# A change to a kernel

A Trainium2 kernel in Tile. Each change is traced through the code before it is run; then its result is given, and at the end why.

## The inputs

From the reference program:

~~~python
D_MODEL = 1024
BATCH = 1
SEQ = 512
DEPTH = 2
RET_HEADS = 4
RET_DK = 128
RET_DV = 128
FOX_HEADS = 8
FOX_DH = 64
D_FF = 2816
CHUNK = 128
Q_BLOCK = 128
ROPE_BASE = 10000.0
EPS = 1e-6
RET_QK = RET_HEADS * RET_DK
RET_V = RET_HEADS * RET_DV
FOX_W = FOX_HEADS * FOX_DH
IN_SPLITS = (RET_QK, RET_QK, RET_V, RET_V, FOX_W, FOX_W, FOX_W, FOX_HEADS, D_MODEL, D_MODEL)
IN_COLS = sum(IN_SPLITS)
kernel_name = "hybrid_retention_forgetting_attention_macaron"
_drawn_inputs = setup_inputs
def setup_inputs(seed: int = 0) -> dict:
    key = jax.random.key(seed)
    ks = jax.random.split(key, 16)
    f32 = jnp.float32
    def nrm(k, shape, fan_in):
        return jax.random.normal(k, shape, f32) * (fan_in ** -0.5)
    def gain(k, shape):
        return 1.0 + 0.02 * jax.random.normal(k, shape, f32)
    return {
        "x": jax.random.normal(ks[0], (BATCH, SEQ, D_MODEL), f32),
        "norm_ffn1": gain(ks[1], (DEPTH, D_MODEL)),
        "w_ffn1_in": nrm(ks[2], (DEPTH, D_MODEL, 2 * D_FF), D_MODEL),
        "w_ffn1_out": nrm(ks[3], (DEPTH, D_FF, D_MODEL), D_FF),
        "norm_mix": gain(ks[4], (DEPTH, D_MODEL)),
        "w_in": nrm(ks[5], (DEPTH, D_MODEL, IN_COLS), D_MODEL),
        "b_forget": jax.random.uniform(ks[6], (DEPTH, FOX_HEADS), f32, minval=1.0, maxval=4.0),
        "ret_norm": gain(ks[7], (DEPTH, RET_V)),
        "w_o_ret": nrm(ks[8], (DEPTH, RET_V, D_MODEL), RET_V),
        "w_o_fox": nrm(ks[9], (DEPTH, FOX_W, D_MODEL), FOX_W),
        "w_out": nrm(ks[10], (DEPTH, D_MODEL, D_MODEL), D_MODEL),
        "norm_ffn2": gain(ks[11], (DEPTH, D_MODEL)),
        "w_ffn2_in": nrm(ks[12], (DEPTH, D_MODEL, 2 * D_FF), D_MODEL),
        "w_ffn2_out": nrm(ks[13], (DEPTH, D_FF, D_MODEL), D_FF),
        "norm_final": gain(ks[14], (D_MODEL,)),
    }
def setup_inputs(seed=0):
    import zlib
    import numpy as np
    out = dict(_drawn_inputs(seed))
    spreads = {}
    factors = {'norm_ffn1': 3.833,
     'norm_mix': 2.747,
     'ret_norm': 6.456,
     'norm_ffn2': 5.226,
     'norm_final': 2.872}
    for name, (base, spread) in spreads.items():
        noise = np.random.default_rng([zlib.crc32(name.encode()), seed]).standard_normal(out[name].shape)
        drawn = base * np.exp(spread * noise) if base else spread * noise
        out[name] = __import__('jax').numpy.asarray(drawn.astype(out[name].dtype))
    for name, factor in factors.items():
        out[name] = (out[name] * factor).astype(out[name].dtype)
    return out
~~~

## The kernel

This version passes the check below. Parts that the changes do not touch are left out, as marked.

~~~python
from contextlib import ExitStack
import concourse.bass as bass
from concourse import mybir
from concourse._compat import with_exitstack
F32 = mybir.dt.float32
FR = mybir.dt.float32r
AF = mybir.ActivationFunctionType
ALU = mybir.AluOpType
AX = mybir.AxisListType
PSUM = bass.MemoryType.PSUM
DRAM = bass.MemoryType.DRAM
P = 128
T = 512
D = 1024
KD = D // P
TB = T // P
DEPTH = 2
DFF = 2816
NFF = DFF // P
FF_PARTS = (((0, 4), (4, 4)), ((8, 4), (12, 4)), ((16, 2), (18, 4)))
FF_FIRST = (((2, 4),), ((6, 4), (10, 4)), ((14, 4), (18, 4)))
FF_PAIRED = (((0, 4), (4, 2)), ((6, 4), (10, 4)), ((14, 4), (18, 4)))
RH = 4
FH = 8
FD = 64
EPS = 1e-6
NEG = -1e30
C_RQ, C_RK, C_RV, C_RG = 0, 512, 1024, 1536
C_FQ, C_FK, C_FV, C_FF = 2048, 2560, 3072, 3584
C_GR, C_GF = 3592, 4616
SLOTS = {
    "x": 8, "g": 6, "r": 3, "a": 8, "p": 3, "t": 5,
}
PAIRS = {"xh": 8, "v": 4, "o": 4, "y": 4, "qk": 4}
WB = 3
@with_exitstack
def trunk(
    ctx: ExitStack,
    tc,
    x,
    norm_ffn1,
    w_ffn1_in,
    w_ffn1_out,
    norm_mix,
    w_in,
    b_forget,
    ret_norm,
    w_o_ret,
    w_o_fox,
    w_out,
    norm_ffn2,
    w_ffn2_in,
# ... lines 53 to 60 left out
):
    nc = tc.nc
    V, S, G, PE = nc.vector, nc.scalar, nc.gpsimd, nc.tensor
    const = ctx.enter_context(tc.tile_pool(name="const", bufs=1))
    wp = ctx.enter_context(tc.tile_pool(name="wp", bufs=1))
    sp = ctx.enter_context(tc.tile_pool(name="sp", bufs=1))
    tp = ctx.enter_context(tc.tile_pool(name="tp", bufs=2))
    dp = ctx.enter_context(tc.tile_pool(name="dp", bufs=2, space=DRAM))
    ps = ctx.enter_context(tc.tile_pool(name="ps", bufs=1, space=PSUM))
    def st(tag, name, dt=F32):
        return sp.tile([P, T], dt, tag=tag, bufs=SLOTS[tag], name=name)
    def st2(tag, name, dt=FR):
        return sp.tile([P, 2 * T], dt, tag=tag, bufs=PAIRS[tag], name=name)
    def hl(tag, name):
        t = st2(tag, name)
        return t[:, 0:T], t[:, T:2 * T]
    def wide(name, dt=F32):
        return sp.tile([P, 10 * P], dt, tag="wide", bufs=3, name=name)
    def small(shape, name, dt=F32, bufs=2):
        return tp.tile(shape, dt, tag=name, bufs=bufs, name=name)
    def pst(tag, bufs, name):
        return ps.tile([P, T], F32, tag=tag, bufs=bufs, name=name)
    def acc(name, other=False):
        return pst("lg", 2, name) if other else pst("acc", 3, name)
    def load(dst, src):
        nc.sync.dma_start(dst, src)
    ident = const.tile([P, P], F32, name="ident")
    load(ident, c_ident)
    NV = 6 * KD + DEPTH * 4
    gcol = const.tile([P, P], F32, name="gcol")
    ncol = const.tile([P, P], F32, name="ncol")
    ones = const.tile([P, 1], F32, name="ones")
    G.memset(ones, 1.0)
    mhalf = const.tile([P, TB], F32, name="mhalf")
    G.memset(mhalf, -0.5)
    mask = const.tile([P, P], F32, name="mask")
    def gain(n, l, m):
        c = (n * DEPTH + l) * KD + m
        return gcol[:, c:c + 1]
    def ngain(n, l, m):
        c = (n * DEPTH + l) * KD + m
        return ncol[:, c:c + 1]
    def rgain(l, h):
        c = 6 * KD + l * 4 + h
        return gcol[:, c:c + 1]
    def gains(a, b, parts):
        gvec = st("t", "gvec")[:, 0:P]
        G.memset(gvec, 0.0)
        for r, v in parts:
            v = v.rearrange("l (m p) -> (l m) p", p=P)
            load(gvec[r:r + v.shape[0]], v)
        o = pst("pt", 2, "gT")
        PE.transpose(o[:, 0:P], gvec, ident)
        V.tensor_copy(gcol[:, a:b], o[:, a:b])
        V.tensor_scalar(
            out=ncol[:, a:b], in0=o[:, a:b], scalar1=-1.0, scalar2=None, op0=ALU.mult
        )
    def rest_of_constants():
        gains(DEPTH * KD, NV, (
            (DEPTH * KD, norm_mix), (2 * DEPTH * KD, norm_ffn2), (6 * KD, ret_norm),
        ))
        load(mask, c_mask)
    xs = [st("x", f"x{m}") for m in range(KD)]
    xH, xL = [None] * KD, [None] * KD
    sqa = [None, None]
    def split(src, hi, lo, lo_eng=None):
        S.copy(hi, src)
        (lo_eng or V).tensor_tensor(out=lo, in0=src, in1=hi.bitcast(F32), op=ALU.subtract)
    def rows(w, r0, r1, c0, c1):
        return w[r0:r1, c0:c1].rearrange("(k p) c -> p k c", p=P)
    def halves(nm, dims, idx):
        n = dims[0] * dims[1]
        res = []
        for i, a in enumerate(idx):
            h = wp.tile([P, 1024], FR, tag="wH", bufs=WB, name=f"wH_{nm}{i}")
            lo = wp.tile([P, 1024], FR, tag="wL", bufs=WB, name=f"wL_{nm}{i}")
            h3, l3 = (
                x[:, 0:n].rearrange("p (k c) -> p k c", k=dims[0]) for x in (h, lo)
            )
            split(a, h3, l3)
            res.append((h3, l3))
        return res
    def staged(nm, parts, nk, nc_):
        w = wp.tile([P, 2048], F32, tag="wst", bufs=2, name=f"wst_{nm}")
        w = w[:, 0:nk * nc_].rearrange("p (k c) -> p k c", k=nk)
        for ks, cs, src in parts:
            load(w[:, ks, cs], src)
        return w
    ALL = slice(None)
    last_mm = [None]
    def pair(nm, parts, nk=KD):
        w = staged(nm, parts, nk, 2 * P)
        return halves(nm, (nk, P), [w[:, :, j * P:(j + 1) * P] for j in range(2)])
    def cols2(w, c, r0=0, r1=D):
        return [(ALL, ALL, rows(w, r0, r1, c, c + 2 * P))]
    def mm3(o, wh, wl, mh, ml, first, last):
        PE.matmul(o, wh, mh, start=first, stop=False)
        PE.matmul(o, wh, ml, start=False, stop=False)
        PE.matmul(o, wl, mh, start=False, stop=last)
    def proj(o, w, mvH, mvL, k0=0, nk=KD, first=True, last=True):
        h, lo = w
        for k in range(nk):
            mm3(
                o, h[:, k0 + k], lo[:, k0 + k], mvH[k], mvL[k],
                first and k == 0, last and k == nk - 1,
            )
    def proj_tok(o, b, w, k0, nk, last_k, mvH, mvL):
        h, lo = w
        bs = slice(b * P, (b + 1) * P)
        for k in range(nk):
            kk = k0 + k
            PE.matmul(o, mvH[kk][:, bs], h[:, k], start=kk == 0, stop=False)
            PE.matmul(o, mvH[kk][:, bs], lo[:, k], start=False, stop=False)
            last_mm[0] = PE.matmul(
                o, mvL[kk][:, bs], h[:, k], start=False, stop=kk == last_k
            ).ins
    def square(src, i):
        sq = st("r" if i < 2 else "t", "sq")
        S.activation(sq, src, AF.Square)
        if i < 2:
            sqa[i] = sq
        else:
            G.dma_start(sqa[i % 2], sq, accum_op=ALU.add)
        if i == KD - 1:
            V.tensor_tensor(out=sqa[0], in0=sqa[0], in1=sqa[1], op=ALU.add)
    def prep(n, l, m):
        g = gain(n, l, m)
        src = xs[m]
        xH[m], xL[m] = hl("xh", f"xh{m}")
        S.activation(xH[m], src, AF.Copy, scale=g)
        V.scalar_tensor_tensor(
            out=xL[m], in0=src, scalar=g, in1=xH[m].bitcast(F32),
            op0=ALU.mult, op1=ALU.subtract,
        )
        square(src, m)
    forms = {}
    FORM_TAGS = ("y",) * 2 + ("xh",) * 8 + ("o",) * 4
    FIRST_TAGS = ("y",) * 2 + ("o",) * 4 + ("v",) * 4 + ("qk",) * 4
    tags = [None]
    def scaled(h, lo, src, g):
        S.activation(h, src, AF.Copy, scale=g)
        V.scalar_tensor_tensor(
            out=lo, in0=src, scalar=g, in1=h.bitcast(F32), op0=ALU.mult, op1=ALU.subtract
        )
    def prep_forms(n, l, k):
        prep_blocks(n, l, k)
        prep_sums(n, l, k)
        square(xs[k], 2 * k)
        square(xs[k + 4], 2 * k + 1)
    def prep_blocks(n, l, k, first=False):
        if k == 0:
            tags[0] = iter(FIRST_TAGS if first else FORM_TAGS)
            forms.clear()
        x1, x2 = xs[k], xs[k + 4]
        H2 = T // 2
        b2 = st2(next(tags[0]), f"b2_{k}")
        scaled(b2[:, 0:T], b2[:, T:2 * T], x2, gain(n, l, k + 4))
        if k % 2 == 0:
            forms["n1", k // 2] = st2(next(tags[0]), f"n1_{k}")
        n1 = forms["n1", k // 2][:, (k % 2) * T:(k % 2 + 1) * T]
        scaled(n1[:, 0:H2], n1[:, H2:T], x1[:, 0:H2], ngain(n, l, k))
        for q in range(2):
            def at(t, c):
                return t[:, c + q * P:c + (q + 1) * P]
            forms["b21", k, q] = at(b2, 0), at(b2, T)
            forms["b22", k, q] = at(b2, H2), at(b2, T + H2)
            forms["n11", k, q] = at(n1, 0), at(n1, H2)
    def prep_sums(n, l, k):
        x1, x2 = xs[k], xs[k + 4]
        H2 = T // 2
        b1 = st("t", "b1")
        S.activation(b1, x1, AF.Copy, scale=gain(n, l, k))
        mt = wide("mt")[:, 0:2 * T]
        m1, m2, m3, m4 = (mt[:, i * H2:(i + 1) * H2] for i in range(4))
        V.tensor_tensor(out=m1, in0=b1[:, 0:H2], in1=b1[:, H2:T], op=ALU.subtract)
        V.scalar_tensor_tensor(
            out=m2, in0=x2[:, H2:T], scalar=gain(n, l, k + 4), in1=m1, op0=ALU.mult, op1=ALU.add
        )
        V.scalar_tensor_tensor(
            out=m3, in0=x2[:, H2:T], scalar=ngain(n, l, k + 4), in1=b1[:, H2:T],
            op0=ALU.mult, op1=ALU.add,
        )
        V.scalar_tensor_tensor(
            out=m4, in0=x2[:, 0:H2], scalar=gain(n, l, k + 4), in1=m2,
            op0=ALU.mult, op1=ALU.subtract,
        )
        mh, ml = st2(next(tags[0]), f"mh{k}"), st2(next(tags[0]), f"ml{k}")
        split(mt, mh, ml)
        for q in range(2):
            def at(t, c):
                return t[:, c + q * P:c + (q + 1) * P]
            for i in range(4):
                forms[f"m{i + 1}", k, q] = at(mh, i * H2), at(ml, i * H2)
    def to_dram(cols, n, nm):
        o = pst("pt", 2, f"{nm}T")
        PE.transpose(o[0:n, 0:P], cols, ident)
        sb = small([P, P], "rowsT")
        V.tensor_copy(sb[0:n], o[0:n, 0:P])
        d = dp.tile([n, P], F32, tag=f"d{n}", name=f"{nm}_d")
        load(d, sb[0:n])
        return d
    def bcast(row, tag, nm):
        t = st(tag, nm)
        load(t, row.to_broadcast([P, T]))
        return t
    def flat(d):
        return d.rearrange("(o b) t -> o (b t)", o=1)
    def rstd(src, count, nm, tag="pt", bufs=2):
        o = pst(tag, bufs, f"{nm}s")
        for b in range(TB):
            PE.matmul(o[:, b:b + 1], src[:, b * P:(b + 1) * P], ones, start=True, stop=True)
        return rpow(o[:, 0:TB], count, nm)
    def rpow(sums, count, nm):
        n = sums.shape[1]
        ms, r = small([P, n], f"ms{nm}"), small([P, n], f"rs{nm}")
        V.tensor_scalar(
            out=ms, in0=sums, scalar1=1.0 / count, scalar2=EPS, op0=ALU.mult, op1=ALU.add
        )
        G.tensor_tensor(out=r, in0=ms, in1=mhalf[:, 0:n], op=ALU.pow)
        return r
    def stats():
        rtok = rstd(sqa[0], D, "x")
        return rtok, bcast(flat(to_dram(rtok, TB, "r")), "r", "R")
    U_TAGS = ("g",) * 3 + ("p",) + ("a",) * 4
    places = {}
    def new_places(tags):
        places.update(zip(("A12", "A11", "S1", "S3", "A22", "free"), ("wst", "wst") + tags))
    def next_places():
        p = dict(places)
        places.update({
            "A12": p["free"], "A11": p["S1"], "S1": p["S3"], "S3": p["A11"], "A22": p["A12"],
            "free": p["A22"],
        })
    def wtile(w, i):
        tag = w if i % 4 else "y"
        pool, bufs = (wp, WB) if i % 4 else (sp, PAIRS["y"])
        return pool.tile([P, 1024], FR, tag=tag, bufs=bufs, name=f"{w}_{i}")
    ring = [0]
    def ffn_group(w, f, n, todo, rtok, aside):
        cw = n * P
        nk = 1024 // cw
        nh = 4 // nk
        ca, cb = f * P, DFF + f * P
        def v3(t):
            return t.rearrange("p (k c) -> p k c", k=nk)
        def place(nm, tag=None):
            tag = tag or places[nm]
            nm = f"{nm}_{f}"
            if tag == "wst":
                t = wp.tile([P, 2048], F32, tag="wst", bufs=2, name=f"wst_{nm}")
                return [t[:, s * 1024:(s + 1) * 1024] for s in range(nh)]
            if tag == "a":
                return [st("a", f"{nm}_{s}") for s in range(2 * nh)]
            return [st2(tag, f"{nm}_{s}", F32) for s in range(nh)]
        def piece(ts, r, c, s):
            n = 4 // len(ts)
            return (
                ts[s].rearrange("p (k c) -> p k c", k=n),
                rows(w, r + s * n * P, r + (s + 1) * n * P, c, c + cw),
            )
        def plain(ts, r, c):
            for s, t in enumerate(ts):
                load(*piece(ts, r, c, s))
            return ts
        def summed(ts, r0, c0, r1, c1):
            for s, t in enumerate(ts):
                load(*piece(ts, r0, c0, s))
                G.dma_start(*piece(ts, r1, c1, s), accum_op=ALU.add)
            return ts
        K2 = 4 * P
        raw = {}
        raw["A12"] = plain(place("A12"), K2, ca)
        raw["A11"] = plain(place("A11"), 0, ca)
        raw["S1"] = summed(place("S1", aside), 0, cb, K2, cb)
        raw["S3"] = summed(place("S3", aside), 0, ca, 0, cb)
        raw["A22"] = plain(place("A22"), K2, cb)
        next_places()
        def weights(nm):
            res = []
            for s in range(nh):
                h, lo = wtile("wH", ring[0]), wtile("wL", ring[0])
                ring[0] += 1
                ts = raw[nm]
                n = len(ts) // nh
                for i in range(n):
                    c = slice(i * 1024 // n, (i + 1) * 1024 // n)
                    split(ts[s * n + i], h[:, c], lo[:, c])
                res.append((v3(h), v3(lo)))
            return res
        def mm(*args, **kw):
            last_mm[0] = PE.matmul(*args, skip_group_check=True, **kw).ins
        def step(nm, form, banks, first):
            wh = weights(nm)
            for q in range(2):
                o = banks[q][:, 0:cw]
                for k in range(4):
                    h, lo = (x[:, k % nk] for x in wh[k // nk])
                    sh, sl = forms[form, k, q]
                    mm(o, sh, h, start=first and k == 0, stop=False)
                    mm(o, sh, lo, start=False, stop=False)
                    mm(o, sl, h, start=False, stop=k == 3)
        def more(nm, by, out):
            n = max(len(raw[nm]), len(raw[by]))
            def bit(ts, s):
                m = n // len(ts)
                z = ts[0].shape[1] // m
                return ts[s // m][:, s % m * z:(s % m + 1) * z]
            for s in range(n):
                V.tensor_tensor(
                    out=bit(raw[out], s), in0=bit(raw[nm], s), in1=bit(raw[by], s), op=ALU.add
                )
            raw[nm + by] = raw[out]
        def halves_of(t):
            return [t[:, q * T:q * T + cw] for q in range(2)]
        Y = [acc("Y0"), pst("po", 1, "Y1")]
        step("A12", "b21", Y, True)
        X = [acc("X0"), acc("X1")]
        step("A11", "n11", X, True)
        for go in todo[0:1]:
            go()
        c1 = halves_of(wide("c1"))
        for q in range(2):
            S.copy(c1[q], X[q][:, 0:cw])
            V.tensor_tensor(out=c1[q], in0=Y[q][:, 0:cw], in1=c1[q], op=ALU.subtract)
        more("S1", "A11", "A11")
        step("S1A11", "m2", X, False)
        for go in todo[1:]:
            go()
        d = halves_of(wide("d"))
        for q in range(2):
            S.copy(d[q], X[q][:, 0:cw])
        with tc.issue_after(last_mm[0]):
            r = rtok()
        W = [acc("W0", True), acc("W1", True)]
        step("S1", "m1", W, True)
        for q in range(2):
            S.activation(c1[q], c1[q], AF.Silu, scale=r[:, q:q + 1])
        step("S3", "m3", X, False)
        e = [st("t", f"e{q}")[:, 0:cw] for q in range(2)]
        for q in range(2):
            S.copy(e[q], X[q][:, 0:cw])
            V.tensor_tensor(out=e[q], in0=e[q], in1=W[q][:, 0:cw], op=ALU.subtract)
        more("S1A11", "A12", "A12")
        step("S1A11A12", "b22", W, False)
        for q in range(2):
            V.tensor_tensor(out=d[q], in0=W[q][:, 0:cw], in1=d[q], op=ALU.subtract)
            S.activation(d[q], d[q], AF.Silu, scale=r[:, 2 + q:3 + q])
            V.scalar_tensor_tensor(
                out=d[q], in0=e[q], scalar=r[:, 2 + q:3 + q], in1=d[q],
                op0=ALU.mult, op1=ALU.mult,
            )
        step("A22", "m4", X, False)
        for q in range(2):
            V.scalar_tensor_tensor(
                out=c1[q], in0=X[q][:, 0:cw], scalar=r[:, q:q + 1], in1=c1[q],
                op0=ALU.mult, op1=ALU.mult,
            )
        return [c1[0], c1[1], d[0], d[1]]
    def turned(ub, j, u):
        o = pst("pt", 2, "uT")
        for b in range(TB):
            PE.transpose(o[:, b * P:(b + 1) * P], ub[b][:, j * P:(j + 1) * P], ident)
        tag = U_TAGS[len(u)]
        h, lo = st(tag, "uH", FR), st(tag, "uL", FR)
        split(o, h, lo)
        u.append((h, lo))
    def ffn_in(rtok, w, groups, aside, u):
        todo = []
        ring[0] = 0
        for i, (f, n) in enumerate(groups):
            ub = ffn_group(w, f, n, todo, rtok, aside if i == 0 else None)
            todo = [
                lambda ub=ub, js=js: [turned(ub, j, u) for j in js]
                for js in (range(0, n // 2), range(n // 2, n))
            ]
        return todo
    def ffn_plain(w, mk):
        u, sil = [], []
        cha = mk(w, 0)
        chb = mk(w, DFF, True)
        for k in range(4):
            prep_blocks(0, 0, k, True)
        for k in range(2):
            prep_sums(0, 0, k)
        rtok = rpow(sums(), D, "x")
        R = bcast(flat(to_dram(rtok, TB, "r")), "r", "R")
        for jj in range(2):
            o = acc("pa")
            proj(o, cha[jj], xH, xL)
            t = st("t", "t1")
            V.tensor_tensor(out=t, in0=o, in1=R, op=ALU.mult)
            s = st("p", "sil")
            S.activation(s, t, AF.Silu)
            sil.append(s)
        for jj in range(2):
            o = acc("pb", True)
            proj(o, chb[jj], xH, xL)
            t = st("t", "t2")
            V.tensor_tensor(out=t, in0=o, in1=R, op=ALU.mult)
            V.tensor_tensor(out=t, in0=t, in1=sil[jj], op=ALU.mult)
            h, lo = st(U_TAGS[jj], "uH", FR), st(U_TAGS[jj], "uL", FR)
            split(t, h, lo)
            u.append((h, lo))
        for k in range(2, 4):
            prep_sums(0, 0, k)
        return u, rtok
    def lazy(make):
        got = []
        def get():
            if not got:
                got.append(make())
            return got[0]
        return get
    def ffn(l, which, w_i, w_o, done, paired, first=None):
        rtok = lazy(lambda: rstd(sqa[0], D, "x"))
        parts = FF_FIRST if first else FF_PAIRED if paired else FF_PARTS
        new_places(("xh",) * 4 if first else ("v", "v", "qk", "qk"))
        for pi, groups in enumerate(parts):
            last = pi == len(parts) - 1
            u = []
            if first and pi == 0:
                u, rt = ffn_plain(w_i[l], first)
                rtok = lambda: rt
            todo = ffn_in(
                rtok, w_i[l], groups, "a" if pi == 0 and (first or which == 2) else None, u
            )
            if first and pi == 0:
                rest_of_constants()
            f1 = groups[-1][0] + groups[-1][1]
            f0 = 0 if pi == 0 else groups[0][0]
            nf = f1 - f0
            n0 = nf - groups[-1][1]
            for mi in range(KD // 2):
                ms = (mi, mi + 4) if last and paired else (2 * mi, 2 * mi + 1)
                os_ = [acc("po", mi % 2 == 1) for _ in range(2)]
                r0 = f0 * P
                wt = staged(f"o{which}{l}_{f0}_{mi}", [], nf, 2 * P)
                if ms[1] == ms[0] + 1:
                    load(wt, rows(w_o[l], r0, r0 + nf * P, ms[0] * P, (ms[1] + 1) * P))
                else:
                    for jj in range(2):
                        c = slice(jj * P, (jj + 1) * P)
                        load(wt[:, :, c], rows(w_o[l], r0, r0 + nf * P, ms[jj] * P, (ms[jj] + 1) * P))
                for k0, k1 in ((0, n0), (n0, nf)):
                    nk = k1 - k0
                    h, lo = (
                        wp.tile([P, 1024], FR, tag=t, bufs=WB, name=f"{t}_o")[:, 0:nk * 2 * P]
                        .rearrange("p (k c) -> p k c", k=nk) for t in ("wH", "wL")
                    )
                    split(wt[:, k0:k1], h, lo)
                    if mi == 0:
                        for go in todo[0 if k0 == 0 else 1:1 if k0 == 0 else 2]:
                            go()
                    for jj in range(2):
                        c = slice(jj * P, (jj + 1) * P)
                        if mi == 0 and k0:
                            assert len(u) == nf
                        proj(
                            os_[jj], (h[:, :, c], lo[:, :, c]),
                            [x[0] for x in u[k0:k1]], [x[1] for x in u[k0:k1]],
                            nk=nk, first=k0 == 0, last=k1 == nf,
                        )
                for jj in range(2):
                    m = ms[jj]
                    V.scalar_tensor_tensor(
                        out=xs[m], in0=os_[jj], scalar=0.5, in1=xs[m],
                        op0=ALU.mult, op1=ALU.add,
                    )
                    if last and not paired:
                        done(m)
                if last and paired:
                    done(mi)
    def ffn_last(l, w_i, w_o):
        rtok = lazy(lambda: rstd(sqa[0], D, "x"))
        new_places(("v", "v", "qk", "qk"))
        xt = [[None, None] for _ in range(TB)]
        gf = []
        def turn():
            for n in range(2):
                for b in range(TB):
                    xt[b][n] = st("x" if n else "r" if b < 3 else "p", f"xt{b}{n}")
                    o = pst("pt", 2, "xtp")
                    for m in range(4):
                        PE.transpose(
                            o[:, m * P:(m + 1) * P], xs[n * 4 + m][:, b * P:(b + 1) * P], ident
                        )
                    S.copy(xt[b][n], o)
            for n in range(2):
                g = st("x", f"gf{n}")
                load(
                    g, norm_final[n * T:(n + 1) * T].rearrange("(o d) -> o d", o=1).to_broadcast([P, T])
                )
                gf.append(g)
        def add(b, n, o, c0=0, c1=T):
            xv = xt[b][n][:, c0:c1]
            V.scalar_tensor_tensor(
                out=xv, in0=o, scalar=0.5, in1=xv, op0=ALU.mult, op1=ALU.add
            )
            return xv
        ss = [small([P, 4], f"ss{b}", bufs=1) for b in range(TB)]
        def added(b, n, o, c0=0, c1=T, col=0):
            xv = add(b, n, o[:, 0:c1 - c0], c0, c1)
            sq = st("a", "sqf")
            S.activation(sq[:, c0:c1], xv, AF.Square, accum_out=ss[b][:, col:col + 1])
            eng = G if b < TB - 1 else V
            eng.tensor_tensor(out=xv, in0=xv, in1=gf[n][:, c0:c1], op=ALU.mult)
        def finish(b, cols):
            s1 = small([P, 1], "s1")
            V.tensor_reduce(out=s1, in_=ss[b][:, 0:cols], op=ALU.add, axis=AX.X)
            r1 = rpow(s1, D, "f")
            for n in range(2):
                if n == 0:
                    S.activation(xt[b][n], xt[b][n], AF.Copy, scale=r1)
                else:
                    V.tensor_scalar(
                        out=xt[b][n], in0=xt[b][n], scalar1=r1, scalar2=None, op0=ALU.mult
                    )
                load(out[0, b * P:(b + 1) * P, n * T:(n + 1) * T], xt[b][n])
# ... lines 579 to 593 left out
        for pi, groups in enumerate(FF_PARTS):
            last = pi == len(FF_PARTS) - 1
            u = []
            todo = ffn_in(rtok, w_i[l], groups, None if pi else "a", u)
            f0, nf = groups[0][0], sum(n for _, n in groups)
            def product(o, b, unit, c0=0, c1=T):
                k, h, lo = unit
                bs = slice(b * P, (b + 1) * P)
                for i in range(2):
                    uh, ul = (x[:, bs] for x in u[k + i])
                    hh, ll = h[:, i, c0:c1], lo[:, i, c0:c1]
                    PE.matmul(o, uh, hh, start=k + i == 0, stop=False)
                    PE.matmul(o, uh, ll, start=False, stop=False)
                    PE.matmul(o, ul, hh, start=False, stop=k + i == nf - 1)
            if pi == 0:
                turn()
            for n in range(2):
                if last and n == 1:
                    break
                os_ = [acc(f"po{b}", b % 2 == n) for b in range(TB)]
                for unit in units(f0, nf, n):
                    if todo:
                        todo.pop(0)()
                    for b in range(TB):
                        product(os_[b], b, unit)
                for b in range(TB):
                    if last:
                        added(b, 0, os_[b])
                    else:
                        add(b, n, os_[b])
        kept = list(units(f0, nf, 1))
        os_ = [acc(f"pz{b}", b % 2 == 1) for b in range(2)]
        for unit in kept:
            for b in range(2):
                product(os_[b], b, unit)
        for b in range(2):
            added(b, 1, os_[b], col=1)
            finish(b, 2)
        for b in range(2, TB):
            cs = ((0, T),) if b < TB - 1 else ((0, T // 2), (T // 2, T))
            for i, (c0, c1) in enumerate(cs):
                o = acc(f"pz{b}{i}", (b + i) % 2 == 1)
                for unit in kept:
                    product(o[:, 0:c1 - c0], b, unit, c0, c1)
                added(b, 1, o, c0, c1, col=1 + i)
            finish(b, 1 + len(cs))
    def mix(l):
        w = w_in[l]
        def vproj(c0, nm):
            vH, vL = [], []
            os_ = []
            def part(q):
                if q == 0:
                    os_.extend(acc(f"pv{b}", b == TB - 1) for b in range(TB))
                r0 = q * T
                n = f"{nm}{l}{q}"
                wt = staged(n, [(ALL, ALL, rows(w, r0, r0 + T, c0, c0 + T))], 4, T)
                for i, wh in enumerate(halves(n, (2, T), [wt[:, 0:2], wt[:, 2:4]])):
                    for b in range(TB):
                        proj_tok(os_[b], b, wh, q * 4 + 2 * i, 2, KD - 1, xH, xL)
                if q == 1:
                    for b in range(TB):
                        h, lo = hl("v", "v")
                        S.activation(h, os_[b], AF.Copy, scale=rtok[:, b:b + 1])
                        V.scalar_tensor_tensor(
                            out=lo, in0=os_[b], scalar=rtok[:, b:b + 1], in1=h.bitcast(F32),
                            op0=ALU.mult, op1=ALU.subtract,
                        )
                        vH.append(h)
# ... lines 663 to 666 left out
        cd = dp.tile([FH, T], F32, tag="dc", name="c_d")
        def forget():
# ... lines 669 to 680 left out
            for k in range(KD):
                wk = ws[k // 4][:, k % 4]
                PE.matmul(of, wk, xH[k], start=k == 0, stop=False)
                PE.matmul(of, wk, xL[k], start=False, stop=k == KD - 1)
            z = st("t", "z")[0:FH]
            V.tensor_copy(z, of[32:32 + FH])
            V.tensor_tensor(out=z, in0=of[0:FH], in1=z, op=ALU.add)
            V.tensor_tensor(out=z, in0=z, in1=R[0:FH], op=ALU.mult)
            V.tensor_scalar(out=z, in0=z, scalar1=bf, scalar2=None, op0=ALU.add)
            lz = st("t", "lz")[0:FH]
            V.scalar_tensor_tensor(out=lz, in0=z, scalar=-1.0, in1=z, op0=ALU.mult, op1=ALU.min)
            S.activation(lz, lz, AF.Exp)
            S.activation(lz, lz, AF.Ln, bias=1.0)
            V.scalar_tensor_tensor(out=z, in0=z, scalar=0.0, in1=lz, op0=ALU.min, op1=ALU.subtract)
            one = st("a", "one")[0:FH]
            G.memset(one, 1.0)
            V.tensor_tensor_scan(lz, one, z, 0.0, ALU.mult, ALU.subtract)
            load(cd, lz)
        oH, oL = [None] * 4, [None] * 4
        qs, ks = {}, {}
        def fqk(p):
            got = []
            def fq():
# ... lines 704 to 708 left out
                o = acc("pq")
                proj(o, got[0], xH, xL)
                q = st("t", "qt")
                V.scalar_tensor_tensor(
                    out=q, in0=o, scalar=FD ** -0.5, in1=R, op0=ALU.mult, op1=ALU.mult
                )
                qp = hl("qk", "q")
                for hh in range(2):
                    qq = qp[hh]
                    a, b = slice(hh * 64, hh * 64 + 64), slice(64 - hh * 64, 128 - hh * 64)
                    S.copy(qq[a], q[a])
                    G.tensor_tensor(out=qq[b], in0=q[a], in1=qq[a].bitcast(F32), op=ALU.subtract)
                    qs[2 * p + hh] = qq
            def fk():
                o = acc("pk")
                proj(o, got[1], xH, xL)
                for hh in range(2):
                    a = slice(hh * 64, hh * 64 + 64)
                    kd = st("t", f"kd{hh}")
                    for b in (slice(0, 64), slice(64, 128)):
                        V.tensor_tensor(out=kd[b], in0=o[a], in1=R[a], op=ALU.mult)
                    k1, k2 = hl("qk", f"k{hh}")
                    split(kd, k1, k2, G)
                    ks[2 * p + hh] = (k1, k2)
# ... lines 733 to 735 left out
        def probs(h, i):
            if i == 0:
                neg, diag = bcast(cd[h:h + 1], "a", f"neg{h}"), st("a", f"diag{h}")
                G.tensor_tensor(
                    out=diag.rearrange("p (b t) -> p b t", b=TB),
                    in0=neg.rearrange("p (b t) -> p b t", b=TB),
                    in1=mask.unsqueeze(1).to_broadcast([P, TB, P]), op=ALU.add,
                )
                soft[h] = (wide(f"pr{h}"), neg, diag)
# ... lines 745 to 792 left out
        def gated(o, tag, nm):
            t = st(tag, nm)
            V.tensor_tensor(out=t, in0=o, in1=R, op=ALU.mult)
            return t
        def gate(gi, m0):
            got = []
            def one(jj):
                if jj == 0:
                    c0 = (C_GR, C_GF)[gi]
                    got.extend(pair(f"g{l}{gi}{m0}", cols2(w, c0 + m0 * P)))
                o = acc("pg")
                proj(o, got[jj], xH, xL)
                gates[gi, m0 + jj] = gated(o, "g", "gt")
            return [lambda: one(0), lambda: one(1)]
# ... lines 807 to 810 left out
        def rqk(h):
            got = []
            def one(n):
# ... lines 814 to 819 left out
                CR, SR = rot
# ... lines 821 to 826 left out
                o = acc("prq")
                proj(o, got[n], xH, xL)
                a, bb = st("t", "ra"), st("t", "rb")
                V.tensor_tensor(out=a, in0=o, in1=CR, op=ALU.mult)
                V.tensor_tensor(out=bb[0:64], in0=o[64:128], in1=SR[64:128], op=ALU.mult)
                V.tensor_tensor(out=bb[64:128], in0=o[0:64], in1=SR[0:64], op=ALU.mult)
                G.tensor_tensor(out=a, in0=a, in1=bb, op=ALU.add)
                hi, lo = hl("qk", "rq")
                split(a, hi, lo, G)
                rqks[h, n] = (hi, lo)
            return [lambda: one(0), lambda: one(1)]
        def rgate(h0):
            got = []
            def one(jj):
                if jj == 0:
                    got.extend(pair(f"rg{l}{h0}", cols2(w, C_RG + h0 * P)))
                o = acc("prg")
                proj(o, got[jj], xH, xL)
                sgs[h0 + jj] = gated(o, "g", "sg")
            return [lambda: one(0), lambda: one(1)]
        decs = {}
        def retain(h):
            env = {}
            def score(j):
# ... lines 851 to 859 left out
                sc = pst("lg", 2, "sc")
                mm3(sc[:, :n], kH[:, js], kL[:, js], qH[:, j * P:], qL[:, j * P:], True, True)
                s = st("a", "s")
                V.tensor_tensor(out=s[:, :n], in0=sc[:, :n], in1=decs[h][:, :n], op=ALU.mult)
# ... lines 864 to 870 left out
            def post():
# ... lines 872 to 881 left out
                G.tensor_tensor(out=osb, in0=osb, in1=sg, op=ALU.mult)
                yH[h], yL[h] = hl("y", "y")
                split(osb, yH[h], yL[h], G)
            return [lambda j=j: score(j) for j in range(TB)] + [post]
        def interleave(main, fill):
            done = 0
            for i, f in enumerate(main):
                f()
                upto = (i + 1) * len(fill) // len(main)
                while done < upto:
                    fill[done]()
                    done += 1
        def step(h):
            res = []
            for i in range(TB):
                if h < FH:
                    res.append(lambda i=i: probs(h, i))
                if h > 0:
                    res.append(lambda i=i: weigh(h - 1, i))
            return res
        rv_units[0]()
        with tc.issue_after(last_mm[0]):
            rtok = rstd(sqa[0], D, "x")
            R = bcast(flat(to_dram(rtok, TB, "r")), "r", "R")
# ... lines 906 to 912 left out
        for f in fqk(0):
            f()
        interleave(step(0) + step(1), fqk(1))
        interleave(step(2) + step(3), fqk(2) + gate(0, 0))
        interleave(step(4) + step(5), fqk(3) + gate(1, 0))
        interleave(step(6) + step(7) + step(8), gate(0, 2))
        mH, mL = [], []
        def m_pair(m):
            return hl("v" if m < 4 else "qk", f"m{m}")
        for m in range(0, KD, 2):
            for gi in range(2):
# ... lines 924 to 931 left out
            for jj in range(2):
                g0, g1 = gates[0, m + jj], gates[1, m + jj]
                with tc.issue_after(last_exp[0]):
                    S.activation(g0, g0, AF.Sigmoid)
                    S.activation(g1, g1, AF.Sigmoid)
                o2 = acc("pyr", True)
                proj(o2, ch[jj], yH, yL, nk=4)
                V.tensor_tensor(out=g0, in0=o2, in1=g0, op=ALU.mult)
                o1 = acc("pyf", True)
                proj(o1, ch[jj], oH, oL, k0=4, nk=4)
                V.tensor_tensor(out=g1, in0=o1, in1=g1, op=ALU.mult)
                G.tensor_tensor(out=g0, in0=g0, in1=g1, op=ALU.add)
                hi, lo = m_pair(m + jj)
                split(g0, hi, lo, G)
                mH.append(hi)
                mL.append(lo)
        for k in range(KD // 2):
# ... lines 949 to 953 left out
            for jj in range(2):
                m = k + 4 * jj
                o = acc("pw", k % 2 == 1)
                proj(o, ch[jj], mH, mL)
                V.tensor_tensor(out=xs[m], in0=o, in1=xs[m], op=ALU.add)
            prep_forms(2, l, k)
    ssx = const.tile([P, 2 * TB], F32, name="ssx")
    def sums():
        o = small([P, TB], "sumx")
        V.tensor_tensor(out=o, in0=ssx[:, 0:TB], in1=ssx[:, TB:2 * TB], op=ALU.add)
        return o
    def first_pair(w, c0, aside=False):
        n = 2 if aside else 4
        if aside:
            ts = [st("a", "w0").rearrange("p (k c) -> p k c", k=n) for _ in range(4)]
        else:
            t = wp.tile([P, 2048], F32, tag="wst", bufs=2, name="wst_first")
# ... lines 971 to 975 left out
        for jj in range(2):
            res.append([
                wp.tile([P, 1024], FR, tag=tag, bufs=WB, name=f"{tag}_first")
                .rearrange("p (k c) -> p k c", k=KD) for tag in ("wH", "wL")
            ])
        for jj in range(2):
# ... lines 982 to 986 left out
        return res
    def inputs():
        for hf in range(2):
            xi = []
            for b in range(TB):
                t = st("g", "xi")
                load(t, x[0, b * P:(b + 1) * P, hf * T:(hf + 1) * T])
                xi.append(t)
            if hf == 0:
                gains(0, DEPTH * KD, ((0, norm_ffn1),))
            for m in range(hf * 4, hf * 4 + 4):
                o = pst("pt", 2, "xT") if m % 2 else pst("lg", 2, "xT")
                for b in range(TB):
                    PE.transpose(o[:, b * P:(b + 1) * P], xi[b][:, (m % 4) * P:(m % 4 + 1) * P], ident)
                if m % 2:
                    S.copy(xs[m], o)
                else:
                    V.tensor_copy(xs[m], o)
                xH[m], xL[m] = hl("xh", f"xh{m}")
                scaled(xH[m], xL[m], xs[m], gain(0, 0, m))
            for b in range(TB):
                sq = st("r", "sq")
                c = hf * TB + b
                S.activation(sq, xi[b], AF.Square, accum_out=ssx[:, c:c + 1])
    inputs()
    for l in range(DEPTH):
        ffn(l, 1, w_ffn1_in, w_ffn1_out, lambda m: prep(1, l, m), False, None if l else first_pair)
        mix(l)
        if l + 1 < DEPTH:
            ffn(l, 2, w_ffn2_in, w_ffn2_out, lambda k: prep_forms(0, l + 1, k), True)
        else:
            ffn_last(l, w_ffn2_in, w_ffn2_out)
def _tables():
    import numpy as np
    f = np.float32
    half = P // 2
    inv = np.power(f(10000.0), -np.arange(0, P, 2, dtype=f) / f(P)).astype(f)
# ... lines 1024 to 1038 left out
_INS = [
# ... lines 1040 to 1042 left out
_CONSTS = ["c_cos", "c_sin", "c_decay", "c_mask", "c_ident"]
def kernel(**inputs):
# ... lines 1045 to 1048 left out
    nc = bacc.Bacc(
        "TRN2", target_bir_lowering=False, num_devices=1, dynamic_dma_scratch_size=2048
    )
    tables = _tables()
    arrays, args = {}, []
    for name in _INS + _CONSTS:
        a = np.ascontiguousarray(inputs[name] if name in inputs else tables[name])
        arrays[f"in_{name}"] = a
        args.append(
            nc.dram_tensor(f"in_{name}", a.shape, mybir.dt.from_np(a.dtype), kind="ExternalInput").ap()
        )
    o = nc.dram_tensor("out_0", (1, T, D), F32, kind="ExternalOutput").ap()
    with tile.TileContext(nc, schedule_with_timeline_sim=True) as tc:
        trunk(tc, *args, o)
    r = run_bass_kernel_spmd(nc, [arrays], core_ids=[0])
    return r.results[0]["out_0"]
~~~

## The check

Each version is built for the chip and then run in the instruction-level simulator with its race detector on. The run must end, and the outputs must be finite and agree with the reference within bounds. A version can fail by a data race, a semaphore race, a deadlock, NaN or inf, wrong values, a read of memory that it has not written, or a refusal by the build. The simulator fills memory that was never written with NaN and refuses most reads of bytes that still belong to an earlier tile. Tile gives a tile its slot at its first write; tiles of one tag take their slots in the order in which the code first writes them, while other ready work may be reordered; a deadlock over slots is found when the kernel is built.

## Change 1, to the kernel above

~~~diff
--- before.py
+++ after.py
@@ -31,7 +31,7 @@
 SLOTS = {
     "x": 8, "g": 6, "r": 3, "a": 8, "p": 3, "t": 5,
 }
-PAIRS = {"xh": 8, "v": 4, "o": 4, "y": 4, "qk": 4}
+PAIRS = {"xh": 4, "xg": 4, "v": 4, "o": 4, "y": 4, "qk": 4}
 WB = 3
 @with_exitstack
 def trunk(
@@ -186,7 +186,7 @@
     def prep(n, l, m):
         g = gain(n, l, m)
         src = xs[m]
-        xH[m], xL[m] = hl("xh", f"xh{m}")
+        xH[m], xL[m] = hl("xh" if m < 4 else "xg", f"xh{m}")
         S.activation(xH[m], src, AF.Copy, scale=g)
         V.scalar_tensor_tensor(
             out=xL[m], in0=src, scalar=g, in1=xH[m].bitcast(F32),
@@ -194,8 +194,8 @@
         )
         square(src, m)
     forms = {}
-    FORM_TAGS = ("y",) * 2 + ("xh",) * 8 + ("o",) * 4
-    FIRST_TAGS = ("y",) * 2 + ("o",) * 4 + ("v",) * 4 + ("qk",) * 4
+    FORM_TAGS = ("y",) * 2 + ("xh",) * 4 + ("xg",) * 4 + ("o",) * 4
+    FIRST_TAGS = ("y",) * 2 + ("o",) * 4 + ("v",) * 4
     tags = [None]
     def scaled(h, lo, src, g):
         S.activation(h, src, AF.Copy, scale=g)
@@ -213,8 +213,12 @@
             forms.clear()
         x1, x2 = xs[k], xs[k + 4]
         H2 = T // 2
-        b2 = st2(next(tags[0]), f"b2_{k}")
-        scaled(b2[:, 0:T], b2[:, T:2 * T], x2, gain(n, l, k + 4))
+        if first:
+            b2 = xH[k + 4], xL[k + 4]
+        else:
+            t = st2(next(tags[0]), f"b2_{k}")
+            b2 = t[:, 0:T], t[:, T:2 * T]
+            scaled(b2[0], b2[1], x2, gain(n, l, k + 4))
         if k % 2 == 0:
             forms["n1", k // 2] = st2(next(tags[0]), f"n1_{k}")
         n1 = forms["n1", k // 2][:, (k % 2) * T:(k % 2 + 1) * T]
@@ -222,8 +226,8 @@
         for q in range(2):
             def at(t, c):
                 return t[:, c + q * P:c + (q + 1) * P]
-            forms["b21", k, q] = at(b2, 0), at(b2, T)
-            forms["b22", k, q] = at(b2, H2), at(b2, T + H2)
+            forms["b21", k, q] = tuple(at(t, 0) for t in b2)
+            forms["b22", k, q] = tuple(at(t, H2) for t in b2)
             forms["n11", k, q] = at(n1, 0), at(n1, H2)
     def prep_sums(n, l, k):
         x1, x2 = xs[k], xs[k + 4]
@@ -474,7 +478,7 @@
     def ffn(l, which, w_i, w_o, done, paired, first=None):
         rtok = lazy(lambda: rstd(sqa[0], D, "x"))
         parts = FF_FIRST if first else FF_PAIRED if paired else FF_PARTS
-        new_places(("xh",) * 4 if first else ("v", "v", "qk", "qk"))
+        new_places(("qk", "qk", "xh", "xh") if first else ("v", "v", "qk", "qk"))
         for pi, groups in enumerate(parts):
             last = pi == len(parts) - 1
             u = []
@@ -1002,7 +1006,7 @@
                     S.copy(xs[m], o)
                 else:
                     V.tensor_copy(xs[m], o)
-                xH[m], xL[m] = hl("xh", f"xh{m}")
+                xH[m], xL[m] = hl("xh" if m < 4 else "xg", f"xh{m}")
                 scaled(xH[m], xL[m], xs[m], gain(0, 0, m))
             for b in range(TB):
                 sq = st("r", "sq")
~~~

### Trace

1. The hunks in order.
 - `PAIRS`: `"xh": 8` becomes `"xh": 4, "xg": 4`. This touches pool `sp`, with tiles of [P, 1024].
 - `prep`: `xH[m], xL[m]` come from `"xh"` for m < 4, else from `"xg"`.
 - `FORM_TAGS`: the eight `xh` entries become four `xh` and four `xg`. `FIRST_TAGS` loses its last four entries, `("qk",) * 4`.
 - `prep_blocks`: with `first`, `b2` is the pair `xH[k + 4], xL[k + 4]` and nothing is written. Otherwise a tile `t` is taken and written as before. `forms["b21"]` and `forms["b22"]` are built from the two halves.
 - `ffn`: the places for `first` change from `("xh",) * 4` to `("qk", "qk", "xh", "xh")`.
 - `inputs`: the same tag choice as in `prep`.

2. Space. One `st2` tile is 2·512·4 = 4096 bytes per partition. Before, `xh` held 8 of them; now `xh` and `xg` hold 4 each. The sum is unchanged, so the SBUF total is unchanged. `PAIRS[tag]` finds `"xg"` because the dictionary has it.

3. Does the `FIRST_TAGS` iterator run out? `prep_blocks` with `first` calls `next` only at `if k % 2 == 0`.
 - k=0 takes `y` (n1_0), k=1 takes none, k=2 takes `y` (n1_2), k=3 takes none.
 - `prep_sums` takes two per k: k=0 gives o, o; k=1 gives o, o; k=2 gives v, v; k=3 gives v, v.
 - That makes 2 + 8 = 10 draws against 2+4+4 = 10 entries.
 
 The iterator is created at `if k == 0`, which still stands before the first `next`. The counts agree.

4. Does `FORM_TAGS` still match? `prep_forms` runs blocks and then sums for each k.
 - k=0: b2 y, n1 y, mh xh, ml xh.
 - k=1: b2 xh, mh xh, ml xg.
 - k=2: b2 xg, n1 xg, mh xg, ml o.
 - k=3: b2 o, mh o, ml o.
 
 That is 14 draws against 2+4+4+4 entries. No tag exceeds its 4 slots.

5. Are the values in the aliased `b2` right? The removed lines wrote `scaled(..., x2, gain(n, l, k + 4))` with `x2 = xs[k + 4]`, called as `prep_blocks(0, 0, k, True)`. `inputs` writes `scaled(xH[m], xL[m], xs[m], gain(0, 0, m))`. For k=0 both are `xs[4]` times `gain(0,0,4)`; for k=3 both are `xs[7]` times `gain(0,0,7)`. The same two instructions make high and low parts with the same operands. `xs[m]` is not changed between: its first update is the `scalar_tensor_tensor` with `0.5` after the products of `ffn`. The values are equal.

6. Do the slices line up? `hl` returns `t[:, 0:T], t[:, T:2 * T]`. The old `at(b2, T + H2)` for q=1 was columns 512+256+128 to 512+256+256 = 896:1024. The new `at(t, H2)` on the low half is its columns 384:512, hence tile columns 896:1024. For the high half `at(t, 0)` with q=0 is 0:128 in both. In the non-first branch `t[:, 0:T]` and `t[:, T:2 * T]` give the same pair. The generator inside `tuple(...)` is consumed at once, so `q` is not captured late. `step` unpacks `sh, sl = forms[form, k, q]`, which takes a tuple of two. The operands are `FR` tiles in SBUF used as stationary operands, as the old `b2` was.

7. Can the `xg` tiles be overwritten while the forms still use them? They are now read by `step("A12", "b21", ...)` and `step("S1A11A12", "b22", ...)` of all five groups of `FF_FIRST`. Requests for `xg` in the printed code are in `inputs`, `prep` and `FORM_TAGS`. The next after `inputs` is `done(m)`, i.e. `prep(1, 0, m)`, reached at `if last and not paired`, after `ffn_in` of the last part has emitted every group step. The four new `xg` tiles (m=4..7) therefore wait on matmuls that stand earlier in the code. Tile's releases depend on all accessors, including accesses through the forms. Rebinding `xH[m]` does not free the old tile early. No wait points forward.

8. `xh` in the first feed-forward: does anything write it while `xH[0..3]` is live? The four slots are full after `inputs`. Their readers are `proj(o, cha[jj], xH, xL)` and `proj(o, chb[jj], xH, xL)`, two each, all in `ffn_plain`. `prep_blocks` reads only index k+4. `ffn_in` follows `ffn_plain` in the code, so group 1's `A22` loads into `xh` wait for those projections, and the projections need nothing from the group. Part of `first_pair`, which makes `cha` and `chb`, is left out; its printed tiles are `a`, `wst`, `wH`, `wL`.

9. Places by hand. Each group has n=4: cw=512, nk=2, nh=2, so a place is two tiles of `xh` or `qk`, or one `wst` tile.
 - Group 1: A12 wst, A11 wst, S1 and S3 aside in `a`, A22 xh (2).
 - After `next_places`, group 2: A12 xh, A11 qk, S1 qk, S3 wst, A22 wst.
 - Group 3: A12 xh, A11 qk, S1 wst, S3 qk, A22 xh.
 - Group 4: A12 wst, A11 wst, S1 qk, S3 qk, A22 xh, as at the start.
 - Group 5 repeats group 2.
 
 Live maxima inside one group: qk 4, xh 4, wst 2, each within its count. Every earlier group's raws have their last reader, in `weights` or `more`, before the next group's code. The staged `wst` tiles of the products also end before the following part's group.

10. Could prefetching across groups deadlock within a tag? Group 3's A12 (xh) needs two slots. Group 1's A22 and group 2's A12 hold four until `step("A22")` of group 1 and the `b22` step of group 2, both earlier in code. Group 3's A22 needs the other two, freed likewise. For qk, group 3's A11 waits on group 2's S1 and A11, whose readers are earlier too. First writes within each tag follow code order, so each slot wait is on earlier work. `nc.sync` issues the `load`s, gpsimd the `accum_op` copies. No cycle is formed.

11. `qk`, `o`, `v`, `y` at the start: is anyone else in them? In the printed code no tile of `qk` exists before `ffn(0, 1)`; the first sums no longer use it, so its 4 slots are free for S1/S3/A11. `o` and `v` hold mh/ml for the whole feed-forward, 4 each, and are next requested in `mix`, after the groups. `y` holds n1_0 and n1_2, leaving two slots for `wtile` at `i % 4 == 0`, which takes one h and one lo, then needs them free four rings later. Before, b2_0 and n1_0 held two as well. The count closes.

12. Accumulating loads. `summed` does `load` and then `G.dma_start(... accum_op=ALU.add)` on the same tile. The Trainium skill's DMA page says that same-byte accumulation must wait on the earlier DMA's semaphore. Tile tracks that write-after-write dependency per tile, and the tile in `qk` is an ordinary `sp` tile as in `xh`.

13. Later layers. `prep` fills 4 xh and 4 xg in ascending m, read by `mix`. `prep_forms(2, l, k)` comes after every printed projection that reads xH. `ffn(0, 2)`, `ffn_last` and `ffn(1, 1)` keep their raws in `wst`, `v` and `qk` (the first two also in `a`), while forms sit in y, xh, xg, o. For `prep_forms(0, 1, k)` the old forms' readers are the groups already emitted. The hidden lines of `forget` and `units` show no tag and are not judged.

14. Forecast: no fault is met. The riskiest new access is the read of `xH[4..7]` as `b21`/`b22` through all five groups. It is closed by `scaled(xH[m], xL[m], xs[m], gain(0, 0, m))`, which writes the same values, and by the next `xg` writer being `done(m)` after the last `ffn_in`. The version is expected to pass.

Verdict before the run: it passes the check (chance of passing: 90 in 100).

### Result

The version passed the check. It also gave the right result on a Trainium2 chip.

## Why change 1 passed

A near version deadlocked:

~~~text
DeadlockException: Deadlock detected!
Tile S1_6_0_980 (needed by I-982, InstDMACopy from kernel.py::86) is waiting for a slot of tag 'qk' of pool 'sp' (bufs=4); all of that tag's slots are held by A11_6_0_976, A11_6_1_977, A12_6_0_972, A12_6_1_973.
Tile wst_S1_10_1260 (needed by I-1261, InstDMACopy from kernel.py::86) is waiting for a slot of tag 'wst' of pool 'wp' (bufs=2); all of that tag's slots are held by wst_A22_6_991, wst_S3_6_986.
If the tiles on a line above must be live at the same time, raise bufs= for their tag or give some of them another tag.
  line 1063, in kernel: with tile.TileContext(nc, schedule_with_timeline_sim=True) as tc:
~~~

From that version to this one (the hunks that bear on the fault; 10 others are left out):

~~~diff
--- before.py
+++ after.py
@@ -32,5 +32,5 @@
     "x": 8, "g": 6, "r": 3, "a": 8, "p": 3, "t": 5,
 }
-PAIRS = {"xh": 8, "v": 4, "o": 4, "y": 4, "qk": 4}
+PAIRS = {"xh": 4, "xg": 4, "v": 4, "o": 4, "y": 4, "qk": 4}
 WB = 3
 @with_exitstack
@@ -208,26 +208,26 @@
         square(xs[k], 2 * k)
         square(xs[k + 4], 2 * k + 1)
-    def blocks(k, b1, b2):
-        H2 = T // 2
-        for q in range(2):
-            for nm, b, c in (("b11", b1, 0), ("b21", b2, 0), ("b22", b2, H2)):
-                forms[nm, k, q] = tuple(t[:, c + q * P:c + (q + 1) * P] for t in b)
-    def first_blocks():
-        tags[0] = iter(FIRST_TAGS)
-        for k in range(4):
-            blocks(k, (xH[k], xL[k]), (xH[k + 4], xL[k + 4]))
-    def prep_blocks(n, l, k):
+    def prep_blocks(n, l, k, first=False):
         if k == 0:
-            tags[0] = iter(FORM_TAGS)
+            tags[0] = iter(FIRST_TAGS if first else FORM_TAGS)
             forms.clear()
         x1, x2 = xs[k], xs[k + 4]
         H2 = T // 2
-        b2 = st2(next(tags[0]), f"b2_{k}")
-        scaled(b2[:, 0:T], b2[:, T:2 * T], x2, gain(n, l, k + 4))
+        if first:
+            b2 = xH[k + 4], xL[k + 4]
+        else:
+            t = st2(next(tags[0]), f"b2_{k}")
+            b2 = t[:, 0:T], t[:, T:2 * T]
+            scaled(b2[0], b2[1], x2, gain(n, l, k + 4))
         if k % 2 == 0:
-            forms["b1", k // 2] = st2(next(tags[0]), f"b1_{k}")
-        b1 = forms["b1", k // 2][:, (k % 2) * T:(k % 2 + 1) * T]
-        scaled(b1[:, 0:H2], b1[:, H2:T], x1[:, 0:H2], gain(n, l, k))
-        blocks(k, (b1[:, 0:H2], b1[:, H2:T]), (b2[:, 0:T], b2[:, T:2 * T]))
+            forms["n1", k // 2] = st2(next(tags[0]), f"n1_{k}")
+        n1 = forms["n1", k // 2][:, (k % 2) * T:(k % 2 + 1) * T]
+        scaled(n1[:, 0:H2], n1[:, H2:T], x1[:, 0:H2], ngain(n, l, k))
+        for q in range(2):
+            def at(t, c):
+                return t[:, c + q * P:c + (q + 1) * P]
+            forms["b21", k, q] = tuple(at(t, 0) for t in b2)
+            forms["b22", k, q] = tuple(at(t, H2) for t in b2)
+            forms["n11", k, q] = at(n1, 0), at(n1, H2)
     def prep_sums(n, l, k):
         x1, x2 = xs[k], xs[k + 4]
@@ -477,5 +479,5 @@
         rtok = lazy(lambda: rstd(sqa[0], D, "x"))
         parts = FF_FIRST if first else FF_PAIRED if paired else FF_PARTS
-        new_places(("qk",) * 4 if first else ("v", "v", "qk", "qk"))
+        new_places(("qk", "qk", "xh", "xh") if first else ("v", "v", "qk", "qk"))
         for pi, groups in enumerate(parts):
             last = pi == len(parts) - 1
@@ -1005,5 +1007,5 @@
                 else:
                     V.tensor_copy(xs[m], o)
-                xH[m], xL[m] = hl("xh", f"xh{m}")
+                xH[m], xL[m] = hl("xh" if m < 4 else "xg", f"xh{m}")
                 scaled(xH[m], xL[m], xs[m], gain(0, 0, m))
             for b in range(TB):
~~~

The riskiest place is the rotation of buffers in `ffn_group`. `next_places()` moves `A12` to `p["free"]`, `A11` to `p["S1"]` and `S1` to `p["S3"]`. For the group with f = 6 the new line `new_places(("qk", "qk", "xh", "xh") if first` gives `A12` xh, `A11` qk, `S1` qk, with `S3` and `A22` in `wst`. With n = 4 each place in `qk` or `xh` takes two tiles, so `qk` holds 4 against `"qk": 4`.

The near version had `new_places(("qk",) * 4 if first`. There `A12`, `A11` and `S1` of f = 6 all want `qk`: 6 tiles for 4 slots. The message says that: `S1_6_0_980` waits, and the holders are the two `A11_6` and two `A12_6` tiles. These cannot leave, since `more("S1", "A11", "A11")` and `more("S1A11", "A12", "A12")` need `S1` first. The `wst_S1_10` line is likely a consequence.

The near version needed all eight `xH` pairs as forms. Here `n11` is written anew, with the negated gain, into tiles of `y`, so `xH[0..3]` die after `ffn_plain` and their four `xh` slots serve the groups. `xH[4..7]` stay live in `xg`, which the groups never request.

The rule comes from the code and the message: places live together in one tag must fit its bufs.

The trace in hindsight. Step 9 decided it: the rotation recounts as written, peaking at qk 4, xh 4, wst 2. Two statements are false. Step 10: "First writes within each tag follow code order, so each slot wait is on earlier work". The near version keeps that order, yet its `S1_6` waits for tiles that only work after `S1_6` frees; the live count of step 9 is what closes it. Step 11: "then needs them free four rings later". The first part has seven steps of two rings, so it ends at ring 13 and `ring[0] = 0` follows: use 12 and the next use 0 are two apart.

The pass settles the aliased `xH[4..7]` reads and the `y` slots for this build, and the chip run settles the result there. Steps 8 and 13 left the hidden lines of `first_pair`, `forget` and `units` unjudged.

To carry over. When buffers rotate through named places and a change alters which tag a place uses, write out each rotation and compare the tiles of one tag that must be live together with its bufs; the order of first writes does not replace that count.
